# A change to a kernel

A Trainium2 kernel in Tile. Each change is traced through the code before it is run; then its result is given, and at the end why.

## The inputs

From the reference program:

~~~python
D_MODEL = 1024
BATCH = 1
SEQ = 256
DEPTH = 2
GRID_W = 64
CTX_LEN = 256
N_MIXERS = 2
N_ATT_LAYERS = (DEPTH + 1) // 2
N_SSM_LAYERS = DEPTH // 2
ATT_HEADS = 16
ATT_KV_HEADS = 4
HEAD_DIM = 64
ATT_GROUP = ATT_HEADS // ATT_KV_HEADS
ATT_DIM = ATT_HEADS * HEAD_DIM
ATT_IN_DIM = ATT_DIM + 2 * ATT_KV_HEADS * HEAD_DIM
WINDOW = 128
BLOCK = 128
SPAN = BLOCK + 2 * WINDOW
ROPE_BASE = 10000.0
ROPE_AXIS_DIM = HEAD_DIM // 2
SSM_D_INNER = 2 * D_MODEL
SSM_HEAD_DIM = 64
SSM_HEADS = SSM_D_INNER // SSM_HEAD_DIM
SSM_GROUPS = 4
SSM_GROUP_HEADS = SSM_HEADS // SSM_GROUPS
SSM_STATE = 128
SSM_CONV_W = 5
SSM_CHUNK = 128
SSM_CONV_DIM = SSM_D_INNER + 2 * SSM_GROUPS * SSM_STATE
SSM_IN_DIM = SSM_D_INNER + SSM_CONV_DIM + 2 * SSM_HEADS
SSM_NORM_GROUPS = SSM_GROUPS
FF_DIM = 4 * D_MODEL
N_MOD = 6
ALPHA = (2.0 * DEPTH) ** 0.25
BETA = (8.0 * DEPTH) ** -0.25
LN_EPS = 1e-5
RMS_EPS = 1e-5
NEG_INF = -1e30
kernel_name = 'hybrid_swa_ssd_flow_backbone'
def setup_inputs(seed: int = 0) -> dict:
    key = jax.random.key(seed)
    ks = jax.random.split(key, 24)
    f = jnp.float32
    d = D_MODEL
    def nrm(k, shape, scale):
        return jax.random.normal(k, shape, f) * scale
    dt0 = jnp.exp(jax.random.uniform(ks[15], (N_SSM_LAYERS, 2, SSM_HEADS), f, math.log(1e-3), math.log(1e-1)))
    return {
        'x': nrm(ks[0], (BATCH, SEQ, d), 1.0),
        'c': nrm(ks[1], (BATCH, d), 1.0),
        'ctx': nrm(ks[2], (BATCH, CTX_LEN, d), 1.0),
        'c_ctx': nrm(ks[3], (d,), 1.0),
        'w_mod': nrm(ks[4], (DEPTH, d, N_MOD * d), 0.5 * d ** -0.5),
        'b_mod': nrm(ks[5], (DEPTH, N_MOD * d), 0.02),
        'ln_mix_g': 1.0 + nrm(ks[6], (DEPTH, d), 0.02),
        'ln_mix_b': nrm(ks[7], (DEPTH, d), 0.02),
        'ln_ff_g': 1.0 + nrm(ks[8], (DEPTH, d), 0.02),
        'ln_ff_b': nrm(ks[9], (DEPTH, d), 0.02),
        'att_w_in': nrm(ks[10], (N_ATT_LAYERS, d, ATT_IN_DIM), d ** -0.5),
        'att_w_out': nrm(ks[11], (N_ATT_LAYERS, ATT_DIM, d), BETA * ATT_DIM ** -0.5),
        'att_sink': nrm(ks[12], (N_ATT_LAYERS, ATT_HEADS), 0.5),
        'ssm_w_in': nrm(ks[13], (N_SSM_LAYERS, d, SSM_IN_DIM), d ** -0.5),
        'ssm_conv_w': nrm(ks[14], (N_SSM_LAYERS, SSM_CONV_W, SSM_CONV_DIM), SSM_CONV_W ** -0.5),
        'ssm_conv_b': nrm(ks[16], (N_SSM_LAYERS, SSM_CONV_DIM), 0.02),
        'ssm_dt_bias': dt0 + jnp.log(-jnp.expm1(-dt0)),
        'ssm_a_log': jnp.log(jax.random.uniform(ks[17], (N_SSM_LAYERS, 2, SSM_HEADS), f, 1.0, 16.0)),
        'ssm_d': 1.0 + nrm(ks[18], (N_SSM_LAYERS, SSM_HEADS), 0.1),
        'ssm_norm_g': 1.0 + nrm(ks[19], (N_SSM_LAYERS, SSM_D_INNER), 0.02),
        'ssm_w_out': nrm(ks[20], (N_SSM_LAYERS, SSM_D_INNER, d), BETA * SSM_D_INNER ** -0.5),
        'ff_w1': nrm(ks[21], (DEPTH, d, FF_DIM), d ** -0.5),
        'ff_w2': nrm(ks[22], (DEPTH, FF_DIM, d), BETA * FF_DIM ** -0.5),
    }
def setup_inputs(seed=0):
    import zlib
    import numpy as np
    out = dict(_drawn_inputs(seed))
    spreads = {}
    factors = {'ctx': 5.478,
     'b_mod': 3.136,
     'att_sink': 64.0,
     'ssm_conv_b': 8.0,
     'ssm_d': 8.0,
     'ssm_norm_g': 36.208}
    for name, (base, spread) in spreads.items():
        noise = np.random.default_rng([zlib.crc32(name.encode()), seed]).standard_normal(out[name].shape)
        drawn = base * np.exp(spread * noise) if base else spread * noise
        out[name] = __import__('jax').numpy.asarray(drawn.astype(out[name].dtype))
    for name, factor in factors.items():
        out[name] = (out[name] * factor).astype(out[name].dtype)
    return out
~~~

## The kernel

This version passes the check below. Parts that the changes do not touch are left out, as marked.

~~~python
from contextlib import ExitStack
import numpy as np
import concourse.bass as bass
import concourse.tile as tile
from concourse import mybir
F32 = mybir.dt.float32
F32R = mybir.dt.float32r
BF16 = mybir.dt.bfloat16
AF = mybir.ActivationFunctionType
ALU = mybir.AluOpType
AX = mybir.AxisListType
PSUM = bass.MemoryType.PSUM
DRAM = bass.MemoryType.DRAM
ALPHA = 4.0 ** 0.25
# ... lines 15 to 22 left out
NVEC = _o
# ... lines 24 to 31 left out
class Net:
    def __init__(self, tc, aps):
        self.tc, self.nc, self.a = tc, tc.nc, aps
        self.raw, self.wready, self.wpos, self.wout = None, {}, 0, 0
    def emit_w(self, n, halves=None):
        nc = self.nc
        half = n % 2
        if half == 0:
            self.raw = self.wraw.tile([128, 2048], F32, tag="raw", name=f"raw{n}")
            nc.sync.dma_start(self.raw, self.a["wall"][n // 2])
        raw = self.raw
        src = raw[:, half * 1024:(half + 1) * 1024]
        if halves is None:
            wh = self.wsp.tile([128, 1024], F32R, tag="wh", name=f"wh{n}")
            wl = self.wsp.tile([128, 1024], F32R, tag="wl", name=f"wl{n}")
            self.wready[n] = (wh, wl)
            halves = [(wh[:, 0:512], wl[:, 0:512]), (wh[:, 512:1024], wl[:, 512:1024])]
        for q, (h, l) in enumerate(halves):
# ... lines 50 to 62 stand in the diff
        wh, wl = w
        for k in ks:
            mm(ps, wh[:, k, :], ah[k][:, c0:c1], start=(k == 0), stop=False)
            mm(ps, wh[:, k, :], al[k][:, c0:c1], start=False, stop=False)
            mm(ps, wl[:, k, :], ah[k][:, c0:c1], start=False, stop=(k == 7))
    def bank(self, tag, name, shape=(128, 512)):
        return self.ps.tile(list(shape), F32, tag=tag, name=name, bufs=dict(mm=4, aux=3, md=1)[tag])
    def vec(self, n):
        return self.vecs[:, VEC[n][0]:VEC[n][1]]
    def mods_mm(self, ps, k, wm):
        n = wm.shape[1] // 4
# ... lines 74 to 81 stand in the diff
        pt = ps[:, 256:512]
        for c in range(q):
            nc.tensor.transpose(pt[:, c * 128:(c + 1) * 128], m4[:, c * 128:(c + 1) * 128], self.ident)
        ptv = pt[:, :n].rearrange("p (c j r) -> p j c r", c=q, j=4)
        for j0, w, t in cuts:
            bm = self.vec("bmod")[:, i * 48 + t:i * 48 + t + w]
            for v in range(2):
                nc.vector.tensor_tensor(self.mT[i][:, v, t:t + w].rearrange("p (j c) -> p j c", c=q),
                                        ptv[:, j0:j0 + w // q, :, v], bm.rearrange("p (j c) -> p j c", c=q),
                                        op=ALU.add)
            if 8 <= t < 16 or t == 32:
                nc.vector.tensor_scalar(self.mT[i][:, :, t:t + w], self.mT[i][:, :, t:t + w], 1.0, None, op0=ALU.add)
    def mods_load(self, i, b, k):
# ... lines 95 to 107 stand in the diff
            pass
    def affine(self, name, gv, bv, streams, scale, shift):
        nc = self.nc
        t = self.cst.tile([128, 6, 8], F32, name=name)
        for s in streams:
            nc.gpsimd.tensor_mul(t[:, 2 * s, :], gv, scale[:, s, :])
            nc.gpsimd.tensor_mul(t[:, 2 * s + 1, :], bv, scale[:, s, :])
            nc.gpsimd.tensor_add(t[:, 2 * s + 1, :], t[:, 2 * s + 1, :], shift[:, s, :])
        nc.gpsimd.tensor_scalar(t[:, 4, :], gv, ALPHA, 0.0, op0=ALU.mult, op1=ALU.add)
        nc.gpsimd.tensor_scalar(t[:, 5, :], bv, ALPHA, 0.0, op0=ALU.mult, op1=ALU.add)
        return t
    def split_u(self, s, k, src, sc, sh, uh, ul):
        nc = self.nc
        c = slice(256 * s, 256 * s + 256)
        nc.scalar.activation(uh[k][:, c], src, AF.Identity, bias=sh, scale=sc)
        t = self.tmp.tile([128, 256], F32, tag="t1", name="ut")
        nc.vector.tensor_scalar(t, src, sc, sh, op0=ALU.mult, op1=ALU.add)
        nc.vector.tensor_sub(ul[k][:, c], t, uh[k][:, c].bitcast(F32))
# ... lines 126 to 151 stand in the diff
            self.nc.tensor.matmul(ps[j:j + 32, :256], self.ones, src[:, m - ms[0], :], start=(m < 4), stop=(m >= 4))
    def spread(self, ps, nm):
        nc = self.nc
        sm = self.tmp.tile([128, 256], F32, tag="t1", name=f"{nm}s")
        nc.scalar.copy(sm, ps[:, :256])
        b = self.bank("aux", f"{nm}b")
        nc.tensor.matmul(b[:, :256], self.avg, sm, start=True, stop=True)
        return b[:, :256]
    def rstd(self, ps, nm, scale, eps):
        nc = self.nc
        sm = self.tmp.tile([128, 256], F32, tag="t1", name=f"{nm}s")
        nc.scalar.copy(sm, ps[:, :256])
        t = self.bank("aux", f"{nm}t")
        for i in range(2):
            nc.tensor.matmul(t[:, i:i + 1], sm[:, 128 * i:128 * i + 128], self.avg[:, 0:1], start=True, stop=True)
        r = self.tmp.tile([128, 2], F32, tag="r2", name=f"{nm}r")
        nc.scalar.activation(r, t[:, 0:2], AF.Sqrt, bias=eps, scale=scale)
        nc.vector.reciprocal(r, r)
        d = self.tmp.tile([128, 256], F32, tag="t1", name=f"{nm}d")
        b = self.bank("aux", f"{nm}b")
        for i in range(2):
            c = slice(128 * i, 128 * i + 128)
# ... lines 174 to 206 stand in the diff
        for q in range(4):
            xs = X[:, 2 * q:2 * q + 2, :]
            nc.vector.tensor_tensor(xs, xs, mu.unsqueeze(1).broadcast_to([128, 2, 256]), op=ALU.subtract)
            sq = self.t2.tile([128, 2, 256], F32, tag="t2", name=f"{nm}q")
# ... lines 211 to 241 stand in the diff
                    continue
# ... lines 243 to 266 stand in the diff
        for m in range(8):
            w = self.next_w()
            ps = self.bank("mm", f"{nm}{m}")
            self.gemm(ps, w, ah, al, 0, 512)
            for s in range(2):
                x = self.X[s][:, m, :]
                nc.vector.scalar_tensor_tensor(x, ps[:, 256 * s:256 * s + 256], g[:, s, m:m + 1], x,
                                               op0=ALU.mult, op1=ALU.add)
            yield m
    def hidden(self, ps, c0, c1, fh, fl):
        nc = self.nc
        n = c1 - c0
        r = self.fp.tile(list(fh.shape), F32, tag="r", name="r")
        nc.scalar.activation(r[:, :n], ps, AF.Relu)
        nc.scalar.activation(fh[:, c0:c1], r[:, :n], AF.Square)
        q = self.fp.tile(list(fh.shape), F32, tag="q", name="q")
# ... lines 283 to 289 stand in the diff
                if m not in fs:
                    fs[m] = (self.next_w(),
                             self.fp.tile([128, 256 * len(streams)], F32R, tag="fh", name=f"{nm}fh{m}"),
                             self.fp.tile([128, 256 * len(streams)], F32R, tag="fl", name=f"{nm}fl{m}"))
                w, fh, fl = fs[m]
                c0, c1 = 256 * ss[0], 256 * ss[-1] + 256
# ... lines 296 to 302 stand in the diff
                    if t < 8:
                        hid(t, [0])
                    yield
            else:
                for m in range(8):
                    hid(m, streams)
# ... lines 309 to 315 stand in the diff
                for s, m in self.proj(f"{nm}b{c}", fh, fl, g, streams, LAG, sums if c == 3 else None):
                    if c == 3 and m == 7 and mid is not None:
                        mid(s)
                    yield
    def rope(self, dst, src):
        nc = self.nc
        t = self.aq.tile([128, 256], F32, tag="rt", name="rt", bufs=1)
        nc.vector.tensor_mul(dst, src, self.cos)
        nc.vector.stream_shuffle(t, src, [(i + 16) % 32 for i in range(32)])
        nc.vector.tensor_mul(t, t, self.sin)
        nc.vector.tensor_add(dst, dst, t)
    def kdup(self, hi, lo, g, src):
        nc = self.nc
        a = g % 2
        for b in (a, 1 - a):
            nc.scalar.copy(hi[64 * b:64 * b + 64, g, :], src)
        for b in range(2):
            nc.vector.tensor_sub(lo[64 * b:64 * b + 64, g, :], src, hi[64 * a:64 * a + 64, g, :].bitcast(F32))
    def qsplit(self, e, o, src):
        nc = self.nc
        nc.scalar.copy(e[0:64], src[0:64])
# ... lines 337 to 339 left out
    def scores(self, p, t, q):
        nc = self.nc
        mm = nc.tensor.matmul
# ... lines 343 to 345 left out
        T = 1 if t < 2 else 2
        mx = self.ap.tile([128, 2, 8], F32, tag="st", name=f"st{p}{t}")
# ... lines 348 to 370 left out
        nb, es, sm = mx[:, :, 2:2 + T], mx[:, :, 4:4 + T], mx[:, :, 6:6 + T]
# ... lines 372 to 375 left out
        for a in range(2):
            for tt in range(T):
                nc.scalar.activation(P[a][:, tt * w:tt * w + w], bs[a][:, tt * w:tt * w + w], AF.Exp,
                                     bias=nb[:, a, tt:tt + 1], scale=0.125, accum_out=sm[:, a, tt:tt + 1])
        nc.scalar.activation(es, es, AF.Exp)
        nc.vector.tensor_tensor(sm, sm, es, op=ALU.add)
# ... lines 382 to 387 left out
    def mix(self, p, t, P):
# ... lines 389 to 391 left out
        for a in range(2):
            pt = self.bank("aux", f"pt{p}{t}{a}")
# ... lines 394 to 414 left out
    def v_gemm(self, banks, vs, uh, ul, ks):
        mm = self.nc.tensor.matmul
        for i in range(2):
            for k in ks:
                wh, wl = (w[:, 256 * (k % 2):256 * (k % 2) + 256] for w in vs[k // 2])
# ... lines 420 to 425 left out
    def kv_start(self, uh, ul):
        nc = self.nc
        quarter = self.quarters
        ws = []
# ... lines 430 to 495 left out
        ps = self.bank(tag, f"q{p}")
# ... lines 497 to 510 left out
    def setup(self, ctx):
        tc, nc, a = self.tc, self.nc, self.a
        self.ctx = ctx
        pool = lambda n, b, **k: ctx.enter_context(tc.tile_pool(name=n, bufs=b, **k))
        self.cst = pool("cst", 1)
        self.xp = pool("xp", 1)
        self.act = pool("act", 16)
        self.wraw = pool("wraw", 2)
        self.wsp = pool("wsp", 4)
        self.tmp = pool("tmp", 2)
        self.ps = pool("ps", 4, space=PSUM)
        self.vecs = self.cst.tile([128, NVEC], F32, name="vecs")
        nc.scalar.dma_start(self.vecs, a["vecs"])
        self.con = self.cst.tile([128, 512], F32, name="con")
        self.X = [self.xp.tile([128, 8, 256], F32, name=f"X{s}") for s in range(2)]
        cc = lambda n: self.con[:, CON[n][0]:CON[n][1]]
        self.ident = cc("ident")
        self.tri = cc("tri")
        self.cs = self.cst.tile([128, 8, 32], F32, name="cs")
        nc.vector.memset(self.cs, 0.0)
        nc.scalar.activation(self.cs[:, :, 0:2], self.vec("c").rearrange("p (k v) -> p k v", v=2), AF.Silu)
        self.mT = [self.cst.tile([128, 2, 48], F32, name=f"mT{i}") for i in range(2)]
        self.ones = self.cst.tile([128, 32], F32, name="ones")
# ... lines 534 to 543 stand in the diff
        self.maskb = self.cst.tile([128, 256], BF16, name="maskb")
    def layer0(self):
        tc, nc, a = self.tc, self.nc, self.a
        con = self.rot = self.xp.tile([128, 512], F32, name="con0")
        self.cos, self.sin = con[:, 0:256], con[:, 256:512]
        mT = self.mT[0]
        uh, ul = self.new_act("u0")
        def quarters():
            for h in range(4):
                ps = self.bank("md", f"mod0{h}")
                for k in range(0, 8, 2):
                    wm = self.st.tile([128, 2, 512], F32, tag="wm0", name=f"wm0{h}{k}", bufs=4)
                    nc.sync.dma_start(wm, a["w_mod0"][h, :, k:k + 2, :])
                    for kk in range(2):
                        self.mods_mm(ps, k + kk, wm[:, kk, :])
                for s in range(2):
                    nc.sync.dma_start(self.X[s][:, 2 * h:2 * h + 2, :], a["xT"][s, :, 2 * h:2 * h + 2, :])
                if h == 2:
                    mask = self.st.tile([128, 256], F32, tag="mask", name="mask", bufs=1)
                    nc.sync.dma_start(self.con[:, 128:], a["con"][:, 128:512])
# ... lines 564 to 579 left out
        filler = self.chain(*[self.mods(0, b) for b in range(2, 6)], *[self.mods(1, b) for b in range(2)])
        sums = {}
        with tc.tile_pool(name="wm", bufs=2) as self.wm:
            with tc.tile_pool(name="att1", bufs=1) as self.ap1:
                self.kv_tiles()
                with tc.tile_pool(name="attq", bufs=2) as self.aq:
                    with tc.tile_pool(name="st", bufs=2) as self.st:
                        kq = self.kv_start(uh, ul)
                    with tc.tile_pool(name="att", bufs=2) as self.ap:
                        self.attention(uh, ul, filler, *kq)
            u2h, u2l = self.new_act("u1")
            with tc.tile_pool(name="t2", bufs=2) as self.t2:
                self.run(filler)
                warm = self.tmp.tile([128, 2], F32, tag="r2", name="warm")
                nc.scalar.copy(warm[:, 0:1], oh[7][:, 511:512].bitcast(F32))
                nc.scalar.activation(warm[:, 0:1], self.eps, AF.Sqrt)
                for s, m in self.proj("ao", oh, ol, mT[:, :, 16:24], (0, 1), LAG, sums):
                    if m == 7:
                        if s == 0:
                            aff = self.affine("affm0", self.vec("mixg")[:, 0:8], self.vec("mixb")[:, 0:8], (0, 1),
# ... lines 600 to 606 stand in the diff
            self.fp = _Multi(tc, fp, dict(fh=9, fl=9, r=2, q=2))
            self.u3 = None
            state = {}
            def mid(s):
                if "aff" not in state:
                    state["aff"] = self.affine("afff0", self.vec("ffg")[:, 0:8], self.vec("ffb")[:, 0:8], (0, 1),
                                               self.mT[1][:, :, 8:16], self.mT[1][:, :, 0:8])
                    self.u3 = self.new_act("u2")
                self.ln(s, f"lf0{s}", sums[s], state["aff"], self.u3[0], self.u3[1], self.X[s])
                self.run(self.mods(1, 3 + s))
            self.run(self.ff("f0", u2h, u2l, mT[:, :, 40:48], (0, 1), sums, mid))
    def conv(self, ps, ct, n, out):
        nc = self.nc
        y = self.sp.tile([128, 512], F32, tag="cy", name=f"cy{ct}")[:, :256 * n]
        cw = lambda k: self.vec("convw")[:, 24 * k + ct:24 * k + ct + 1]
        nc.scalar.activation(y, ps, AF.Identity, bias=self.vec("convb")[:, ct:ct + 1], scale=cw(2))
# ... lines 623 to 629 left out
        nc.scalar.activation(t, y, AF.Tanh, scale=0.5)
# ... lines 631 to 636 left out
    def dt_chain(self, uh, ul):
        nc, tc = self.nc, self.tc
        mm = nc.tensor.matmul
        wr = self.wraw.tile([128, 2048], F32, tag="raw", name="wdt")[:, :512]
        nc.sync.dma_start(wr, self.a["wdt"].rearrange("p k c -> p (k c)"))
        wh = self.wsp.tile([128, 1024], F32R, tag="wh", name="wdth")[:, :512]
        wl = self.wsp.tile([128, 1024], F32R, tag="wl", name="wdtl")[:, :512]
        nc.scalar.copy(wh, wr)
        nc.vector.tensor_sub(wl, wr, wh.bitcast(F32))
        wh, wl = wh.rearrange("p (k c) -> p k c", c=64), wl.rearrange("p (k c) -> p k c", c=64)
        ps = self.bank("mm", "dt")[:64, :]
        self.gemm(ps, (wh, wl), uh, ul, 0, 512)
        st = nc.vector.scalar_tensor_tensor
        x, e, s2, po, dt, a, A, R = (self.xl() for _ in range(8))
        den, one = self.sp.tile([128, 256], F32, tag="xc", name="dden"), self.rot[:, :256]
# ... lines 652 to 655 left out
        nc.scalar.activation(e, e, AF.Exp, scale=-1.0)
# ... lines 657 to 663 left out
        st(po, po, 1.0, e, op0=ALU.add, op1=ALU.mult)
        nc.vector.tensor_scalar(x, x, 0.0, None, op0=ALU.max)
        st(dt, po, 2.0, x, op0=ALU.mult, op1=ALU.add)
        nc.vector.tensor_scalar(a, dt, self.aneg, -1.0, op0=ALU.mult, op1=ALU.mult)
        nc.vector.memset(one, 1.0)
        nc.vector.tensor_tensor_scan(A, one, a, 0.0, op0=ALU.mult, op1=ALU.add)
# ... lines 670 to 681 left out
        pt = self.bank("aux", "dtt", (128, 384))
# ... lines 683 to 690 left out
        ps = self.bank("mm", f"z{j}")[:, :256]
# ... lines 692 to 694 left out
        nc.scalar.activation(t, ps, AF.Tanh, scale=0.5)
        nc.vector.scalar_tensor_tensor(z, t, 1.0, ps, op0=ALU.add, op1=ALU.mult)
        self.zs[j] = z
    def ssm_in(self, g, uh, ul):
        nc = self.nc
        mm = nc.tensor.matmul
# ... lines 701 to 705 left out
        ps = self.bank("mm", f"B{g}")
# ... lines 707 to 710 left out
        ps = self.bank("mm", f"C{g}")[:, :256]
# ... lines 712 to 718 left out
        for j in range(4):
# ... lines 720 to 726 left out
            pt = self.bank("aux", f"xt{g}{j}")
# ... lines 728 to 770 left out
    def ssd(self, g, yh, yl):
        nc = self.nc
        sp = self.sp
        mm = nc.tensor.matmul
# ... lines 775 to 777 left out
        for j in range(4):
            M, Cs = [], []
            for d in range(2):
# ... lines 781 to 786 left out
                cuts = (((0, 0, 256, 0), (1, 128, 256, 256)), ((0, 0, 128, 0), (1, 0, 256, 128)))[d]
                for h in range(2):
                    for st, l0, l1, o in cuts:
                        nc.scalar.activation(W[:, h, o:o + l1 - l0], A[:, h, l0:l1], AF.Relu, scale=-1.0,
                                             bias=self.sT[:, st, r + h:r + h + 1])
# ... lines 792 to 801 left out
            for n, (l0, l1, lh, src, o) in enumerate(steps):
                for a in range(2):
                    hc = 64 * (2 * j + a)
                    mv = M[src][:, a, o:o + l1 - l0] if src < 2 else Cs[src - 2][:, a, :]
# ... lines 806 to 810 left out
            sq = self.tmp.tile([128, 256], F32, tag="t1", name="ysq")
# ... lines 812 to 815 left out
        rs = self.rstd(rps, f"rms{g}", 2.0, self.eps4)
# ... lines 817 to 824 left out
    def weave(self, a, b, per=1):
        for _ in a:
            for _ in range(per):
                next(b, None)
        for _ in b:
            pass
    def layer1(self):
        tc, nc, a = self.tc, self.nc, self.a
        uh, ul = self.u3
        mT = self.mT[1]
        yh, yl = self.new_act("y")
        self.zs, self.G, self.nxl = {}, {}, 0
        self.eps4 = self.cst.tile([128, 1], F32, name="eps4")
        nc.vector.memset(self.eps4, 4 * EPS)
        self.dsk = self.cst.tile([128, 16], F32, name="dsk")
        nc.gpsimd.tensor_scalar(self.dsk, self.vec("dskip"), 0.5, 0.0, op0=ALU.mult, op1=ALU.add)
        self.sT = self.cst.tile([128, 2, 192], F32, name="sT")
        self.aneg = self.cst.tile([128, 1], F32, name="aneg")
        nc.scalar.activation(self.aneg, self.vec("alog"), AF.Exp)
        with tc.tile_pool(name="dq", bufs=1, space=DRAM) as dqp:
            dq = dqp.tile([2, 64, 256], F32, name="dq")
            self.dq = dq
            with tc.tile_pool(name="sp", bufs=2) as sp:
                self.sp = _Multi(tc, sp, dict(cy=2, ct=1, B=1, C=2, xt0=2, xt1=2, xw0=1, xw1=1, Bt=1, xc=1,
                                              cf=2, cb=2, S0=1, S1=1, A=2, E=2, W=2))
                for j in range(NZ):
                    self.z_tile(j, uh, ul)
                self.dt_chain(uh, ul)
# ... lines 853 to 875 stand in the diff
class _Multi:
    def __init__(self, tc, pool, bufs):
        self.pool, self.bufs = pool, bufs
    def tile(self, shape, dt, tag, name):
        return self.pool.tile(shape, dt, tag=tag, name=name, bufs=self.bufs[tag])
# ... lines 881 to 886 stand in the diff
    i = {k: np.asarray(v) for k, v in i.items()}
    xT = np.stack([t[0].T.reshape(8, 128, 256).transpose(1, 0, 2) for t in (x, ctx)])
    win = i["att_w_in"][0]
    wv = win[:, 1280:].reshape(8, 128, 256).transpose(1, 0, 2).reshape(1, 128, 2048)
    down = lambda w: [units(w[c * 1024:(c + 1) * 1024]) for c in range(w.shape[0] // 1024)]
# ... lines 892 to 905 stand in the diff
        [col(i["b_mod"]), col(i["ln_mix_g"]), col(i["ln_mix_b"]), col(i["ln_ff_g"]), col(i["ln_ff_b"]),
         col(i["ssm_conv_w"][0]), col(i["ssm_conv_b"][0]), col(i["ssm_norm_g"][0]),
         col(np.repeat(i["ssm_d"][0], 64)),
# ... lines 909 to 919 stand in the diff
    inv = (f(10000.0) ** (-np.arange(0, 32, 2, dtype=f) / f(32))).astype(f)
    tok = np.arange(256)
    ang = np.where((p[:, None] % 64) < 32, (tok // 64)[None, :], (tok % 64)[None, :]).astype(f) * inv[p % 16][:, None]
    sgn = np.where(p % 32 < 16, -1.0, 1.0)[:, None]
    i, j = p[:, None], p[None, :]
    m0 = np.where(j + 128 - i > 128, -8e30, 0.0)
    m1 = np.where(i + 128 - j > 128, -8e30, 0.0)
    return np.concatenate([np.eye(128), 0.125 * (j >= i), np.full((128, 128), 0.125), 0.125 * (i >= j),
                           np.cos(ang.astype(np.float64)), sgn * np.sin(ang.astype(np.float64)), m0, m1], axis=1).astype(f)
def kernel(**inputs):
    from contextlib import ExitStack
# ... lines 931 to 939 stand in the diff
        net.layer0()
# ... lines 941 to 944 stand in the diff
~~~

## The check

Each version is built for the chip and then run in the instruction-level simulator with its race detector on. The run must end, and the outputs must be finite and agree with the reference within bounds. A version can fail by a data race, a semaphore race, a deadlock, NaN or inf, wrong values, a read of memory that it has not written, or a refusal by the build. The simulator fills memory that was never written with NaN and refuses most reads of bytes that still belong to an earlier tile. Tile gives a tile its slot at its first write; tiles of one tag take their slots in the order in which the code first writes them, while other ready work may be reordered; a deadlock over slots is found when the kernel is built.

## Change 1, to the kernel above

~~~diff
--- before.py
+++ after.py
@@ -50,13 +50,15 @@
             c = slice(512 * q, 512 * q + 512)
             nc.scalar.copy(h, src[:, c])
             nc.vector.tensor_sub(l, src[:, c], h.bitcast(F32))
-    def next_w(self, ahead=2):
+    def next_w(self, ahead=2, whole=False):
         n = self.wout
         self.wout += 1
         while self.wpos < min(2 * NU, n + 1 + ahead):
             self.emit_w(self.wpos)
             self.wpos += 1
         wh, wl = self.wready.pop(n)
+        if whole:
+            return wh, wl
         return wh.rearrange("p (k c) -> p k c", c=128), wl.rearrange("p (k c) -> p k c", c=128)
     def gemm(self, ps, w, ah, al, c0, c1, ks=range(8)):
         mm = self.nc.tensor.matmul
@@ -74,8 +76,11 @@
         for j in range(4):
             self.nc.tensor.matmul(ps[32 * j:32 * j + 32, 0:n], self.cs[:, k, :], wm[:, j * n:(j + 1) * n],
                                   start=(k == 0), stop=(k == 7))
-    def mods_out(self, i, ps, n, cuts):
-        nc = self.nc
+    def mods_out(self, i, ps, n, cuts, keep=None):
+        nc = self.nc
+        if keep is not None:
+            nc.scalar.copy(keep, ps[:, 0:n])
+            return
         m4 = self.tmp.tile([128, 256], F32, tag="t1", name="m4")[:, :n]
         nc.scalar.copy(m4, ps[:, 0:n])
         q = n // 128
@@ -95,13 +100,13 @@
         wm = self.wm.tile([128, 1024], F32, tag="wm", name=f"wm{i}{b}{k}")
         self.nc.sync.dma_start(wm, self.a["w_mod"][i, b, :, k, :])
         return wm
-    def mods(self, i, b, loaded=()):
+    def mods(self, i, b, loaded=(), keep=None):
         ps = self.bank("md", f"mod{i}{b}")
         for k in range(8):
             wm = loaded[k] if k < len(loaded) else self.mods_load(i, b, k)
             self.mods_mm(ps, k, wm)
             yield
-        self.mods_out(i, ps, 256, [(0, 8, 8 * b)])
+        self.mods_out(i, ps, 256, [(0, 8, 8 * b)], keep)
         yield
     def run(self, gen):
         for _ in gen:
@@ -126,26 +131,6 @@
     def new_act(self, nm, n=8):
         return ([self.act.tile([128, 512], F32R, tag="ah", name=f"{nm}h{k}") for k in range(n)],
                 [self.act.tile([128, 512], F32R, tag="al", name=f"{nm}l{k}") for k in range(n)])
-    def pilot(self, s, bank):
-        nc = self.nc
-        p = bank[:, 256:512]
-        for m in range(4):
-            nc.tensor.matmul(p[32 * m:32 * m + 32, :], self.ones, self.X[s][:, m, :], start=True, stop=True)
-        sm = self.tmp.tile([128, 256], F32, tag="t1", name="pil")
-        nc.scalar.activation(sm, p, AF.Copy, scale=2.0)
-        nc.tensor.matmul(p, self.avg, sm, start=True, stop=True)
-        for h in range(4):
-            x = self.X[s][:, 2 * h:2 * h + 2, :]
-            nc.vector.tensor_tensor(x, x, p.unsqueeze(1).broadcast_to([128, 2, 256]), op=ALU.subtract)
-    def stats(self, s, bank, m, n):
-        nc = self.nc
-        x = self.X[s][:, m:m + n, :]
-        sq = self.t2.tile([128, 2, 256], F32, tag="t2", name=f"sq{m}")[:, :n, :]
-        nc.scalar.activation(sq, x, AF.Square)
-        for v, src in ((0, x), (64, sq)):
-            for i in range(n):
-                j = v + 32 * ((m + i) % 2)
-                nc.tensor.matmul(bank[j:j + 32, 0:256], self.ones, src[:, i, :], start=(m + i < 2), stop=(m + i >= 6))
     def colsum(self, ps, src, ms):
         for m in ms:
             j = 32 * (m % 4)
@@ -174,33 +159,7 @@
             nc.vector.tensor_scalar(d[:, c], self.ident, r[:, i:i + 1], 32.0 * 1024, op0=ALU.mult, op1=ALU.mult)
             nc.tensor.matmul(b[:, c], self.avg, d[:, c], start=True, stop=True)
         return b[:, :256]
-    def ln_ahead(self, s, nm, bank, X):
-        nc = self.nc
-        sm = self.tmp.tile([128, 256], F32, tag="t1", name=f"{nm}s")
-        nc.scalar.copy(sm, bank[:, 0:256])
-        t = bank[:, 0:4].rearrange("p (i v) -> p i v", v=2)
-        for i in range(2):
-            nc.tensor.matmul(t[:, i, :], sm[:, 128 * i:128 * i + 128], self.sel, start=True, stop=True)
-        mu = bank[:, 256:512]
-        nc.tensor.matmul(mu, self.avg[0:64, :], sm[0:64, :], start=True, stop=True)
-        r = self.tmp.tile([128, 2], F32, tag="r2", name=f"{nm}r")
-        nc.scalar.activation(r, t[:, :, 0], AF.Square)
-        nc.vector.tensor_tensor(r, t[:, :, 1], r, op=ALU.subtract)
-        nc.scalar.activation(r, r, AF.Sqrt, bias=self.eps)
-        nc.vector.reciprocal(r, r)
-        d = self.tmp.tile([128, 256], F32, tag="t1", name=f"{nm}d")
-        for i in range(2):
-            c = slice(128 * i, 128 * i + 128)
-            nc.vector.tensor_scalar(d[:, c], self.ident, r[:, i:i + 1], 32.0 * 1024, op0=ALU.mult, op1=ALU.mult)
-        for q in range(4):
-            xs = X[:, 2 * q:2 * q + 2, :]
-            nc.vector.tensor_tensor(xs, xs, mu.unsqueeze(1).broadcast_to([128, 2, 256]), op=ALU.subtract)
-        rs = self.bank("aux", f"{nm}b")[:, 0:256]
-        for i in range(2):
-            c = slice(128 * i, 128 * i + 128)
-            nc.tensor.matmul(rs[:, c], self.avg, d[:, c], start=True, stop=True)
-        return rs
-    def ln_joint(self, s, nm, mps, X):
+    def ln_rows(self, s, nm, mps, X):
         nc = self.nc
         mu = self.spread(mps, nm + "m")
         vps = self.bank("aux", f"{nm}v")
@@ -211,31 +170,93 @@
             nc.scalar.activation(sq, xs, AF.Square)
             self.colsum(vps, sq, range(2 * q, 2 * q + 2))
         return self.rstd(vps, nm + "w", 1.0, self.eps)
-    def ln(self, s, nm, bank, aff, uh, ul, X, out=None, ahead=False):
-        nc = self.nc
-        rs = (self.ln_ahead if ahead else self.ln_joint)(s, nm, bank, X)
+    def ln(self, s, nm, bank, aff, uh, ul, X):
+        nc = self.nc
+        rs = self.ln_rows(s, nm, bank, X)
         for q in range(4):
             xs = X[:, 2 * q:2 * q + 2, :]
             nc.vector.tensor_tensor(xs, xs, rs.unsqueeze(1).broadcast_to([128, 2, 256]), op=ALU.mult)
             for k in (2 * q, 2 * q + 1):
-                if out is not None:
-                    g, b = (v[:, k:k + 1] for v in aff)
-                    if k in (3, 7):
-                        nc.vector.tensor_scalar(X[:, k, :], X[:, k, :], g, b, op0=ALU.mult, op1=ALU.add)
-                    elif k in (1, 5):
-                        nc.gpsimd.tensor_scalar(X[:, k, :], X[:, k, :], g, b, op0=ALU.mult, op1=ALU.add)
-                    else:
-                        nc.scalar.activation(X[:, k, :], X[:, k, :], AF.Identity, scale=g, bias=b)
-                    continue
                 self.split_u(s, k, X[:, k, :], aff[:, 2 * s, k:k + 1], aff[:, 2 * s + 1, k:k + 1], uh, ul)
                 nc.gpsimd.tensor_scalar(X[:, k, :], X[:, k, :], aff[:, 4, k:k + 1], aff[:, 5, k:k + 1],
                                         op0=ALU.mult, op1=ALU.add)
-            if out is not None:
-                nc.sync.dma_start(out[:, 2 * q:2 * q + 2, :], xs)
-    def proj(self, nm, ah, al, g, streams, lag, sums, off=0):
+    def row(self, r, nm):
+        t = self.tk.tile([128, 1024], F32, tag="row", name=nm, bufs=2)
+        self.nc.sync.dma_start(t, self.a["rows"][r, :].partition_broadcast(128))
+        return t
+    def gate_row(self, m4, r, nm):
+        nc = self.nc
+        t = self.tk.tile([128, 1024], F32, tag="gate", name=nm, bufs=2)
+        nc.sync.dma_start(t, self.a["rows"][r, :].partition_broadcast(128))
+        for h in range(2):
+            ps = self.bank("aux", f"{nm}{h}")
+            for j in range(2):
+                p = 64 * h + 32 * j
+                nc.tensor.matmul(ps[:, 256 * j:256 * j + 256], self.avg[p:p + 1, :], m4[p:p + 1, :],
+                                 start=True, stop=True)
+            c = slice(512 * h, 512 * h + 512)
+            nc.vector.scalar_tensor_tensor(t[:, c], ps, 32.0 * 1024, t[:, c], op0=ALU.mult, op1=ALU.add)
+        return t
+    def down(self, acc, lh, ll, w, k, last, tiles=(0, 1), halves=(0, 1)):
+        mm = self.nc.tensor.matmul
+        wh, wl = w
+        for i in tiles:
+            for h in halves:
+                c = slice(512 * h, 512 * h + 512)
+                ps = acc[i][h]
+                mm(ps, lh(i), wh[:, c], start=(k == 0), stop=False)
+                mm(ps, ll(i), wh[:, c], start=False, stop=False)
+                mm(ps, lh(i), wl[:, c], start=False, stop=last)
+    def add_half(self, acc, i, h, g, x, st):
+        nc = self.nc
+        c = slice(512 * h, 512 * h + 512)
+        t = self.tk.tile([128, 512], F32, tag="gt", name=f"gt{i}{h}", bufs=2)
+        nc.vector.tensor_tensor(t, acc[i][h], g[:, c], op=ALU.mult)
+        nc.vector.tensor_tensor(x[:, c], x[:, c], t, op=ALU.add)
+        nc.vector.bn_stats(st[:, h, :], x[:, c])
+    def moments(self, st, nm):
+        nc = self.nc
+        mv = self.tmp.tile([128, 2], F32, tag="r2", name=f"{nm}mv")
+        nc.vector.bn_aggr(mv, st)
+        nc.scalar.activation(mv[:, 1:2], mv[:, 1:2], AF.Sqrt, bias=self.eps)
+        nc.vector.reciprocal(mv[:, 1:2], mv[:, 1:2])
+        return mv
+    def stat_tile(self, nm):
+        return self.tk.tile([128, 2, 6], F32, tag="bn", name=nm, bufs=2)
+    def ln_mid(self, i, x, st, aff, uh, ul, ag, ab):
+        nc = self.nc
+        mv = self.moments(st, f"lm1{i}")
+        nc.vector.tensor_scalar(x, x, mv[:, 0:1], mv[:, 1:2], op0=ALU.subtract, op1=ALU.mult)
+        c = slice(128 * i, 128 * i + 128)
+        for q in range(2):
+            pt = self.bank("aux", f"ut{i}{q}")
+            for m in range(4):
+                k = 4 * q + m
+                nc.tensor.transpose(pt[:, 128 * m:128 * m + 128], x[:, 128 * k:128 * k + 128], self.ident)
+            for m in range(4):
+                k = 4 * q + m
+                p = pt[:, 128 * m:128 * m + 128]
+                sc, sh = aff[:, 0, k:k + 1], aff[:, 1, k:k + 1]
+                nc.scalar.activation(uh[k][:, c], p, AF.Identity, bias=sh, scale=sc)
+                t = self.tmp.tile([128, 256], F32, tag="t1", name="ut")[:, :128]
+                nc.vector.tensor_scalar(t, p, sc, sh, op0=ALU.mult, op1=ALU.add)
+                nc.vector.tensor_sub(ul[k][:, c], t, uh[k][:, c].bitcast(F32))
+        nc.gpsimd.tensor_tensor(x, x, ag, op=ALU.mult)
+        nc.gpsimd.tensor_tensor(x, x, ab, op=ALU.add)
+    def ln_out(self, i, x, st, g, b):
+        nc = self.nc
+        mv = self.moments(st, f"lf1{i}")
+        for h in range(2):
+            c = slice(512 * h, 512 * h + 512)
+            nc.vector.scalar_tensor_tensor(x[:, c], x[:, c], mv[:, 0:1], g[:, c], op0=ALU.subtract, op1=ALU.mult)
+        for h in range(2):
+            c = slice(512 * h, 512 * h + 512)
+            nc.vector.scalar_tensor_tensor(x[:, c], x[:, c], mv[:, 1:2], b[:, c], op0=ALU.mult, op1=ALU.add)
+            nc.sync.dma_start(self.a["out"][128 * i:128 * i + 128, c], x[:, c])
+    def proj(self, nm, ah, al, g, streams, lag, sums):
         nc = self.nc
         ws = {}
-        for t in range(8 + (lag if len(streams) > 1 else 0)):
+        for t in range(8 + lag):
             for s in streams[::-1]:
                 m = t - (lag if s == 1 else 0)
                 if not 0 <= m < 8:
@@ -243,24 +264,13 @@
                 if m not in ws:
                     ws[m] = self.next_w()
                 ps = self.bank("mm", f"{nm}{s}{m}")[:, :256]
-                self.gemm(ps, ws[m], ah, al, 256 * s + off, 256 * s + off + 256)
+                self.gemm(ps, ws[m], ah, al, 256 * s, 256 * s + 256)
                 x = self.X[s][:, m, :]
                 nc.vector.scalar_tensor_tensor(x, ps, g[:, s, m:m + 1], x, op0=ALU.mult, op1=ALU.add)
-                if sums is not None and len(streams) > 1:
-                    if m % 4 == 3:
-                        if m == 3:
-                            sums[s] = self.bank("aux", f"{nm}sum{s}")
-                        self.colsum(sums[s], self.X[s][:, m - 3:m + 1, :], range(m - 3, m + 1))
-                elif sums is not None:
+                if sums is not None and m % 4 == 3:
                     if m == 3:
                         sums[s] = self.bank("aux", f"{nm}sum{s}")
-                        self.pilot(s, sums[s])
-                        self.stats(s, sums[s], 0, 2)
-                        self.stats(s, sums[s], 2, 2)
-                    elif m == 5:
-                        self.stats(s, sums[s], 4, 2)
-                    elif m > 5:
-                        self.stats(s, sums[s], m, 1)
+                    self.colsum(sums[s], self.X[s][:, m - 3:m + 1, :], range(m - 3, m + 1))
                 yield s, m
     def proj_joint(self, nm, ah, al, g):
         nc = self.nc
@@ -283,7 +293,6 @@
         nc.vector.tensor_mul(q[:, :n], r[:, :n], r[:, :n])
         nc.vector.tensor_sub(fl[:, c0:c1], q[:, :n], fh[:, c0:c1].bitcast(F32))
     def ff(self, nm, uh, ul, g, streams, sums, mid=None):
-        joint = len(streams) > 1
         for c in range(4):
             fs = {}
             def hid(m, ss):
@@ -296,7 +305,7 @@
                 ps = self.bank("mm", f"{nm}a{m}")[:, :c1 - c0]
                 self.gemm(ps, w, uh, ul, c0, c1)
                 self.hidden(ps, c0, c1, fh, fl)
-            if joint and c == 0:
+            if c == 0:
                 for t in range(8 + LAG):
                     if t >= LAG:
                         hid(t - LAG, [1])
@@ -309,7 +318,7 @@
                     yield
             fh = [fs[m][1] for m in range(8)]
             fl = [fs[m][2] for m in range(8)]
-            if c < 3 and joint:
+            if c < 3:
                 for m in self.proj_joint(f"{nm}b{c}", fh, fl, g):
                     yield
             else:
@@ -534,10 +543,7 @@
         nc.vector.memset(self.ones, 1.0)
         self.avg = self.cst.tile([128, 128], F32, name="avg")
         nc.vector.memset(self.avg, 1.0 / (32 * 1024))
-        self.sel = self.cst.tile([128, 2], F32, name="sel")
-        nc.vector.memset(self.sel, 0.0)
-        nc.vector.memset(self.sel[0:64, 0:1], 1.0 / (32 * 1024))
-        nc.vector.memset(self.sel[64:128, 1:2], 1.0 / (32 * 1024))
+        self.gm4 = self.cst.tile([128, 256], F32, name="gm4")
         self.eps = self.cst.tile([128, 1], F32, name="eps")
         nc.vector.memset(self.eps, EPS)
         self.identb = self.cst.tile([128, 128], BF16, name="identb")
@@ -600,7 +606,7 @@
                                               mT[:, :, 32:40], mT[:, :, 24:32])
                         self.ln(s, f"lm0{s}", sums[s], aff, u2h, u2l, self.X[s])
                         if s == 0:
-                            self.run(self.mods(1, 2))
+                            self.run(self.mods(1, 2, keep=self.gm4))
         self.zp = self.ctx.enter_context(tc.tile_pool(name="zp", bufs=1))
         with tc.tile_pool(name="fp", bufs=2) as fp, tc.tile_pool(name="t2b", bufs=2) as self.t2, \
                 tc.tile_pool(name="wm1", bufs=2) as self.wm:
@@ -853,23 +859,68 @@
                 self.run(self.ssm_in(0, uh, ul))
                 for g in range(1, 4):
                     self.weave(self.ssd(g - 1, yh, yl), self.ssm_in(g, uh, ul))
-                gm = mT[:, :, 16:24]
-                self.weave(self.ssd(3, yh, yl), self.proj("so0", yh, yl, gm, (0,), 0, None))
+                acc = [[self.bank("mm", f"so{i}{h}") for h in range(2)] for i in range(2)]
+                st = lambda y, k: (lambda i: y[k % 8][:, 256 * (k // 8) + 128 * i:256 * (k // 8) + 128 * i + 128])
+                def so():
+                    for k in range(12):
+                        self.down(acc, st(yh, k), st(yl, k), self.next_w(whole=True), k, False)
+                        yield
+                self.weave(self.ssd(3, yh, yl), so())
         aff = self.affine("affm1", self.vec("mixg")[:, 8:16], self.vec("mixb")[:, 8:16], (0,),
                           mT[:, :, 32:40], mT[:, :, 24:32])
         u4h, u4l = self.new_act("u4")
-        sums = {}
-        with tc.tile_pool(name="t2c", bufs=2) as self.t2, tc.tile_pool(name="wm2", bufs=8) as self.wm, \
+        with tc.tile_pool(name="tk", bufs=1) as self.tk, tc.tile_pool(name="wm2", bufs=3) as self.wm, \
                 tc.tile_pool(name="fp1", bufs=2) as fp:
-            wm = []
-            for s, m in self.proj("so1", yh, yl, gm, (0,), 0, sums, off=256):
-                wm.append(self.mods_load(1, 5, m))
-            self.ln(0, "lm1", sums[0], aff, u4h, u4l, self.X[0], ahead=True)
-            self.run(self.mods(1, 5, wm))
+            wm = [self.mods_load(1, 5, k) for k in range(3)]
+            X = self.tk.tile([128, 2, 1024], F32, name="Xt")
+            gm = self.gate_row(self.gm4, 0, "gm")
+            ag, ab = self.row(2, "mixg1"), self.row(3, "mixb1")
+            for t in (ag, ab):
+                nc.gpsimd.tensor_scalar(t, t, ALPHA, 0.0, op0=ALU.mult, op1=ALU.add)
+            for i in range(2):
+                for q in range(2):
+                    pt = self.bank("aux", f"xr{i}{q}")
+                    for m in range(4):
+                        nc.tensor.transpose(pt[:, 128 * m:128 * m + 128],
+                                            self.X[0][:, 4 * q + m, 128 * i:128 * i + 128], self.ident)
+                    nc.scalar.copy(X[:, i, 512 * q:512 * q + 512], pt)
+            ws = [self.next_w(whole=True) for _ in range(4)]
+            bn = [self.stat_tile(f"bm{i}") for i in range(2)]
+            for i in range(2):
+                for h in range(2):
+                    for k in range(12, 16):
+                        self.down(acc, st(yh, k), st(yl, k), ws[k - 12], k, k == 15, (i,), (h,))
+                    self.add_half(acc, i, h, gm, X[:, i, :], bn[i])
+                self.ln_mid(i, X[:, i, :], bn[i], aff, u4h, u4l, ag, ab)
+            m4 = self.cst.tile([128, 256], F32, name="gf4")
+            self.run(self.mods(1, 5, wm, keep=m4))
             self.fp = _Multi(tc, fp, dict(fh=9, fl=9, r=2, q=2))
-            self.run(self.ff("f1", u4h, u4l, mT[:, :, 40:48], (0,), sums))
-            self.ln(0, "lf1", sums[0], (self.vec("ffg")[:, 8:16], self.vec("ffb")[:, 8:16]), None, None, self.X[0],
-                    out=a["out"], ahead=True)
+            acc = [[self.bank("mm", f"f1{i}{h}") for h in range(2)] for i in range(2)]
+            gf = self.gate_row(m4, 1, "gf")
+            fg, fb = self.row(4, "ffg1"), self.row(5, "ffb1")
+            for c in range(4):
+                fs = []
+                for m in range(8):
+                    w = self.next_w()
+                    fh = self.fp.tile([128, 256], F32R, tag="fh", name=f"f1fh{m}")
+                    fl = self.fp.tile([128, 256], F32R, tag="fl", name=f"f1fl{m}")
+                    ps = self.bank("aux", f"f1a{m}")[:, :256]
+                    self.gemm(ps, w, u4h, u4l, 0, 256)
+                    self.hidden(ps, 0, 256, fh, fl)
+                    fs.append((fh, fl))
+                lh = lambda m: (lambda i: fs[m][0][:, 128 * i:128 * i + 128])
+                ll = lambda m: (lambda i: fs[m][1][:, 128 * i:128 * i + 128])
+                n = 8 if c < 3 else 4
+                for m in range(n):
+                    self.down(acc, lh(m), ll(m), self.next_w(whole=True), 8 * c + m, False)
+            ws = [self.next_w(whole=True) for _ in range(4)]
+            bn = [self.stat_tile(f"bf{i}") for i in range(2)]
+            for i in range(2):
+                for h in range(2):
+                    for m in range(4, 8):
+                        self.down(acc, lh(m), ll(m), ws[m - 4], 24 + m, m == 7, (i,), (h,))
+                    self.add_half(acc, i, h, gf, X[:, i, :], bn[i])
+                self.ln_out(i, X[:, i, :], bn[i], fg, fb)
     def chain(self, *gs):
         for g in gs:
             yield from g
@@ -881,6 +932,8 @@
 def units(w):
     k, n = w.shape
     return w.reshape(8, 128, n // 256, 2, 128).transpose(2, 1, 3, 0, 4).reshape(n // 256, 128, 2048)
+def kunits(w):
+    return w.reshape(-1, 2, 128, 1024).transpose(0, 2, 1, 3).reshape(-1, 128, 2048)
 def layout(i):
     f = np.float32
     x, ctx = np.asarray(i["x"]), np.asarray(i["ctx"])
@@ -892,14 +945,14 @@
     sin = i["ssm_w_in"][0]
     z, xs, B, C = sin[:, :2048], sin[:, 2048:4096], sin[:, 4096:4608], sin[:, 4608:5120]
     ff = lambda l: [w for c in range(4) for w in (units(i["ff_w1"][l][:, c * 1024:(c + 1) * 1024]),
-                                                 units(i["ff_w2"][l][c * 1024:(c + 1) * 1024]))]
+                                                 (units, kunits)[l](i["ff_w2"][l][c * 1024:(c + 1) * 1024]))]
     tiles = [z[:, :128 * NZ]]
     for g in range(4):
         tiles += [B[:, g * 128:(g + 1) * 128], C[:, g * 128:(g + 1) * 128], xs[:, g * 512:(g + 1) * 512],
                   z[:, max(g * 512, 128 * NZ):(g + 1) * 512]]
     wall = np.concatenate(
         [units(win[:, 1024:1280]), units(win[:, :256]), wv, units(win[:, 256:1024])] + down(i["att_w_out"][0]) + ff(0)
-        + [units(np.concatenate(tiles, axis=1))] + down(i["ssm_w_out"][0]) + ff(1))
+        + [units(np.concatenate(tiles, axis=1))] + [kunits(i["ssm_w_out"][0])] + ff(1))
     col = lambda v: v.reshape(-1, 128).T
     pad = lambda v: np.concatenate([v, np.zeros((128 - len(v), 1), f)])
     vecs = np.concatenate(
@@ -909,11 +962,13 @@
          pad(i["ssm_dt_bias"].reshape(64, 1)), np.tile(i["ssm_a_log"].reshape(64, 1), (2, 1)),
          np.broadcast_to(i["att_sink"][0], (128, 16)),
          np.stack([i["c"][0], i["c_ctx"]]).reshape(2, 8, 128).transpose(2, 1, 0).reshape(128, 16)], axis=1)
+    bm = i["b_mod"][1]
+    rows = np.stack([bm[2048:3072], bm[5120:], i["ln_mix_g"][1], i["ln_mix_b"][1], i["ln_ff_g"][1], i["ln_ff_b"][1]])
     wm = i["w_mod"].reshape(2, 8, 128, 6, 1024).transpose(0, 3, 2, 1, 4)
     wm0 = np.concatenate([wm[0, 0].reshape(128, 8, 4, 256), wm[0, 1].reshape(128, 8, 4, 256)], axis=-1)
     wm0 = wm0.transpose(2, 0, 1, 3)
     wdt = sin[:, 5120:].reshape(8, 128, 64).transpose(1, 0, 2)
-    return {"xT": xT, "wall": wall, "vecs": vecs, "w_mod": wm, "w_mod0": wm0, "wdt": wdt, "con": consts()}
+    return {"xT": xT, "wall": wall, "vecs": vecs, "w_mod": wm, "w_mod0": wm0, "wdt": wdt, "con": consts(), "rows": rows}
 def consts():
     f = np.float32
     p = np.arange(128)
@@ -931,9 +986,9 @@
     import concourse.bacc as bacc
     from concourse.bass_utils import run_bass_kernel_spmd
     arrays = {k: np.ascontiguousarray(v) for k, v in layout(inputs).items()}
-    nc = bacc.Bacc("TRN2", target_bir_lowering=False, num_devices=1)
+    nc = bacc.Bacc("TRN2", target_bir_lowering=False, num_devices=1, dynamic_dma_scratch_size=8192)
     aps = {k: nc.dram_tensor(f"in_{k}", v.shape, F32, kind="ExternalInput").ap() for k, v in arrays.items()}
-    aps["out"] = nc.dram_tensor("out_0_dram", (128, 8, 256), F32, kind="ExternalOutput").ap()
+    aps["out"] = nc.dram_tensor("out_0_dram", (256, 1024), F32, kind="ExternalOutput").ap()
     with tile.TileContext(nc) as tc, ExitStack() as ctx:
         net = Net(tc, aps)
         net.setup(ctx)
@@ -941,4 +996,4 @@
         net.layer1()
     r = run_bass_kernel_spmd(nc, [{f"in_{k}": v for k, v in arrays.items()}], core_ids=[0])
     out = r.results[0]["out_0_dram"]
-    return np.ascontiguousarray(out.transpose(2, 1, 0).reshape(1, 256, 1024))
+    return np.ascontiguousarray(out.reshape(1, 256, 1024))
~~~

### Trace

1. The diff by hunk.
- `next_w`: `whole=True` returns `wh`, `wl` as [128,1024].
- `mods_out`/`mods`: `keep` copies `ps[:, 0:n]` (tag md) to an SBUF tile and skips `mT`.
- `pilot`, `stats`, `ln_ahead`, `sel` removed; `ln_joint` renamed.
- New `row`, `gate_row`, `down`, `add_half`, `moments`, `stat_tile`, `ln_mid`, `ln_out`: pool `tk` (tags row 2, gate 2, gt 2, bn 2), PSUM aux and mm, tmp tags r2 and t1.
- `proj`, `ff`: single-stream branches dropped.
- `setup`: `gm4` [128,256]; `layer0`: `mods(1, 2, keep=self.gm4)`.
- `layer1`: four mm banks `acc`, token-major `Xt` [128,2,1024], `wm2` 8 to 3 slots, new feed-forward loop on aux banks.
- Host: `kunits`, `rows`, output (256,1024), scratch 8192.

2. `keep`. `mods_mm` writes `ps[32 * j:32 * j + 32, 0:n]` for j = 0..3 with n = 256, so all 128 partitions are written before `nc.scalar.copy(keep, ...)`. Partition 32j holds `cs` column 0, the `c` stream, for features 256j..256j+255 of block b. `mT[1][:, :, 16:24]` and `[40:48]` are no longer written. Both printed readers, `gm = mT[:, :, 16:24]` and the `ff("f1", ...)` call, are removed. `affm1` reads 24:40, written by `mods(1, 3 + s)`.

3. `gate_row` values. `avg[p:p + 1, :]` is [1,128] holding 2^-15 and `m4[p:p + 1, :]` is [1,256], so the product is row p on 128 partitions; `32.0 * 1024` undoes the scale exactly. For h = 0, p = 0, 32 give features 0..511; for h = 1, p = 64, 96 give 512..1023, matching `c`. `rows[0] = bm[2048:3072]` is block 2 and `rows[1] = bm[5120:]` is block 5. The second `start=True` clears written-bits only; columns 0:256 keep their data and both groups are single matmuls. The `scalar_tensor_tensor` has one PSUM input. Values agree.

4. `gate_row` banks. Are the two matmuls of one h ordered? The lines are `ps = self.bank("aux", f"{nm}{h}")`, `p = 64 * h + 32 * j` and the output `ps[:, 256 * j:256 * j + 256]`.
- h = 0, j = 0: operands start at partition 0, output bank `gm0`, columns 0:256, partitions 0..127.
- h = 0, j = 1: operands start at partition 32, same bank, columns 256:512, partitions 0..127.
- h = 1: partitions 64 and 96, both into `gm1`.

The Trainium skill, "TensorE: Matmul & The Clock Gate", states that the row of the tile position follows the operands' start partition, and that small-K matmuls in distinct row groups run concurrently, starting within a few ns. With K = 1 these are row tiles 0 and 32, then 64 and 96. All four starts are allowed positions.

The Trainium skill, "PSUM — Partial Sum Buffer", states that different row tiles may not access one bank at the same time, that software must order them, and that two such writes into one bank and quadrant raise the collision error at 4 or more fp32 columns. Here each writes 256 columns over all four quadrants.

What could order them? The two are neighbours in the TensorE stream. Both read `avg` and `m4`, written before either of them. Their outputs are disjoint columns, so neither depends on the other. Tile gives two TensorE instructions queue order only, which does not cover row tiles. No wait, drain or separate tile appears in the printed lines. This is an unordered pair on one bank, first in `gm0`, again in `gm1`, `gf0`, `gf1`. By contrast `mods_mm` and `colsum` use column tiles on disjoint quadrants, which that same PSUM rule permits.

5. `so` accumulation. `kunits` of the (2048,1024) weight gives 8 raw tiles; half n holds rows 128n..128n+127, 16 halves in all, as many as `down(...)` gave. `st(y, k)`: k = 0 reads `y[0][:, 0:128]` for i = 0; k = 11 reads `y[3][:, 256 + 128 * i ...]`; k = 15 reads `y[7][:, 384:512]` for i = 1. This matches the removed `so0` (offset 0) and `so1` (offset 256). Start at k = 0 per bank, stop at k = 15. The lines of `ssd` that write `yh` and any banks it takes are left out, so its use of mm tags while `acc` holds all four, and whether k = 8..11 come from group 2, are not decided here.

6. Weight slots. `wsp` has 4 slots per tag. After k = 11 with `ahead=2`, halves 12 and 13 are emitted. `ws = [self.next_w(whole=True) for _ in range(4)]` emits 14, 15, 16, 17. Halves 12..15 hold the four slots until (i, h) = (1, 1) finishes; the splits of 16 and 17 wait for them. Does a fixed queue order trap them? Slots are given at first write, tag order is 12..17, and other ready work may be reordered past the waiting copy. The matmuls on 12..15 need only `yh`, `yl` and `acc`. Raw tiles: 12/13, 14/15, 16/17 over 2 slots; the first is released after its splits. No cycle. The second `ws` comes at the end, where `min(2 * NU, ...)` stops the prefetch.

7. Other slots.
- row (2): `ag`, `ab` are released after `ln_mid(1)`; `fg`, `fb` are read only in `ln_out`.
- gate (2): `gm`, `gf`. bn (2): `bf` follows `bm`.
- wm (3): each load waits on matmuls that need only `cs` and the md bank.
- mm (4): the `f1` accumulators follow the four `add_half` reads.
- aux (3): `f1a{m}` is read by the Relu alone.
- fh/fl (9): chunk 3 holds 8 live; chunk c+1's second tile waits on `down` of chunk c, which is ready.
- r2 (2): one `mv` per call.
PSUM stays at 4 + 3 + 1 = 8 banks.

8. `ln_mid`, `ln_out`. `X[:, i, 512q...]` is filled for all i, q by transposes into four 128-column ranges. `bn_stats` covers both h before `bn_aggr`; the Trainium skill does not say what shapes these accept. `uh[k][:, c]` is written for columns 0:256 and `gemm(..., 0, 256)` reads those. ScalarE and VectorE both read `pt`; Tile serialises two engines on one bank. `ln_out` forms (x − μ)·g·r + b, which is correct. GpSimd operands are all SBUF. `lh`, `ll` after the loop bind `fs` of chunk 3, and k = 24 + m continues the group begun at k = 0.

9. Space. `tk` needs 8 + 8 + 8 + 4 KiB plus bn; `wm2` falls from 32 to 12 KiB, `t2c` (4 KiB) goes, `cst` gains 2 KiB and scratch shrinks to 8 KiB. The total cannot be formed, and the growth is about 6 KiB against 8 KiB regained.

10. Weighing. Indices, slots and first writes close on the printed lines. The one fault that the printed lines show is step 4: adjacent matmuls from row tiles 0 and 32 (then 64 and 96) write one aux bank with nothing between them, met first in `gate_row(self.gm4, 0, "gm")`. Steps 5 and 8 leave open points that rest on unseen lines and rank below it. The forecast is a PSUM bank conflict, reported as a race.

Verdict before the run: it fails with a data race (chance of passing: 20 in 100).

### Result

The version failed with a data race.

~~~text
PsumBankConflict: PSUM bank conflict (core 0): PE WRITE(gm0_9637) and the earlier PE WRITE(gm0_9637) both use PSUM bank 2, partitions 0-31, and nothing orders them: the earlier instruction is PE instruction #5221 and engine PE is only synchronized with PE instructions through #5171. PSUM collision: two Tensor Engine matmuls from different row tiles (stationary operands at SBUF partitions 0 and 32, tiling mode 32x128) write the same PSUM bank quadrant (partitions 0-127 and 0-127) without ordering. The PE array runs different row tiles of one tiling mode concurrently; on trn2 this is NRT error 1004 (PSUM_COLLISION) at 4 or more fp32 columns per matmul and silently wrong sums at 1-2 columns.
Prior Instruction I-9638 :  PE Matmult out=[dt.float32@gm0_9637_set:[[512, 128], [1, 256]]] in=[dt.float32@gm4_90_set:[[256, 1], [1, 256]], dt.float32@avg_88_set:[[128, 1], [1, 128]]] start_tensor_calc=True stop_tensor_calc=True tile_size=(32, 128) tile_position=(0, 0) 
Current Instruction I-9639 :  PE Matmult out=[dt.float32@gm0_9637_set+256:[[512, 128], [1, 256]]] in=[dt.float32@gm4_90_set+8192:[[256, 1], [1, 256]], dt.float32@avg_88_set+4096:[[128, 1], [1, 128]]] start_tensor_calc=True stop_tensor_calc=True tile_size=(32, 128) tile_position=(32, 0)  update:S[PE_49]+=26
~~~

## Trying a fix

Step 4 found this. Instructions I-9638 and I-9639 are its h = 0 pair, tile positions (0, 0) and (32, 0), both in gm0_9637, bank 2, with PE synchronized only through #5171. The repair must give each of the four row tiles its own bank; `gate_row` serves gm and gf alike.

~~~diff
--- before.py
+++ after.py
@@ -189,11 +189,9 @@
         t = self.tk.tile([128, 1024], F32, tag="gate", name=nm, bufs=2)
         nc.sync.dma_start(t, self.a["rows"][r, :].partition_broadcast(128))
-        for h in range(2):
-            ps = self.bank("aux", f"{nm}{h}")
-            for j in range(2):
-                p = 64 * h + 32 * j
-                nc.tensor.matmul(ps[:, 256 * j:256 * j + 256], self.avg[p:p + 1, :], m4[p:p + 1, :],
-                                 start=True, stop=True)
-            c = slice(512 * h, 512 * h + 512)
+        for j in range(4):
+            ps = self.bank("aux", f"{nm}{j}")[:, :256]
+            p = 32 * j
+            nc.tensor.matmul(ps, self.avg[p:p + 1, :], m4[p:p + 1, :], start=True, stop=True)
+            c = slice(256 * j, 256 * j + 256)
             nc.vector.scalar_tensor_tensor(t[:, c], ps, 32.0 * 1024, t[:, c], op0=ALU.mult, op1=ALU.add)
         return t
~~~

Each aux tile now receives one matmul from one row tile. Four tiles share three slots, so the fourth matmul waits for the `scalar_tensor_tensor` that read the first tile, which itself waited for the first matmul. Features still land at 256j, and PSUM stays at eight banks. The build already accepted the space and the slot order; one more aux tile per call adds no cycle. Values or a later race, not reached before, are the remaining risk. Chance of passing: 85 in 100.

The patched version passed the check.

The pass confirms that the pair in `gm0` was the fault and that the check met no second one; the patched version was not run on a chip. The patch cures the fault at the cost of two more aux tiles and two more vector instructions a call. "one more aux tile per call" is false: two became four. "must give each of the four row tiles its own bank" is too strict: the fourth tile takes a slot that an earlier one has left, and the wait for that slot orders the two writes. The rule asks only that different row tiles of one tiling mode not write one bank and quadrant unordered.

## Why change 1 failed

The rule comes from the message and from the Trainium skill, "PSUM — Partial Sum Buffer": different row tiles must not write one bank and quadrant at once, and software must order them. At 256 columns that page gives error 1004, so a chip would meet the fault too (not run). Nothing protected these lines before the change: `gate_row` is absent from that kernel.

The trace in hindsight. Step 4 decided it. Its repeats in `gm1`, `gf0` and `gf1` were not reached in the failing version, whose run stopped at the first pair.

Step 5 left the `ssd` lines open, step 6 rested on the unprinted `NU`, step 8 left the `bn_stats` shapes open, and step 9 formed no total. The failing version built, which settles space and deadlock over slots for it; the patched version built too, with four aux tiles a call. It differs only in `gate_row`, so its pass settles the `acc`, `ln_mid` and `ln_out` indices, the `bn_stats` shapes and the points left open on `ssd`, in the simulator alone.

To carry over. When a change adds small-K matmuls whose operands start at different partitions (0, 32, 64, 96), check whether two of them write the same PSUM bank and quadrant with nothing ordering them. Disjoint columns and queue order do not separate row tiles.
